# A change to a kernel

A Trainium2 kernel in Tile. Each change is traced through the code before it is run; then its result is given, and at the end why.

## The inputs

From the reference program:

~~~python
D_MODEL = 1024
BATCH = 1
SEQ = 256
DEPTH = 2
GRID_W = 64
CTX_LEN = 256
EPS = 1e-6
SSD_INNER = 1024
SSD_HEAD_DIM = 64
SSD_HEADS = SSD_INNER // SSD_HEAD_DIM
SSD_GROUPS = 4
SSD_HPG = SSD_HEADS // SSD_GROUPS
SSD_STATE = 128
SSD_CONV = 5
SSD_CHUNK = 128
SSD_CONV_DIM = SSD_INNER + 2 * SSD_GROUPS * SSD_STATE
ROPE_FREQS = SSD_STATE // 4
ROPE_BASE = 10000.0
NA_HEAD_DIM = 64
NA_WIDTH = 512
NA_HEADS = NA_WIDTH // NA_HEAD_DIM
NA_ROWS = 8
NA_COLS = 16
GM_WIDTH = 512
GM_GROUPS = 8
GM_GROUP_DIM = GM_WIDTH // GM_GROUPS
GM_CHUNK = 128
N_BRANCH = 3
FFN_HIDDEN = ((8 * D_MODEL + 3 * 256 - 1) // (3 * 256)) * 256
IN_SIZES = (SSD_INNER, SSD_CONV_DIM, 2 * SSD_HEADS, 3 * NA_WIDTH, 2 * GM_WIDTH, N_BRANCH * D_MODEL)
IN_WIDTH = sum(IN_SIZES)
kernel_name = 'hybrid_ssd_natten_gmlp_dit_block'
_first_inputs = setup_inputs
_narrow_inputs = setup_inputs
~~~

The reference program's inputs, by name, type and shape:

~~~text
x: float32 [1, 256, 1024]
c: float32 [1, 1024]
ctx: float32 [1, 256, 1024]
c_ctx: float32 [1024]
w_mod: float32 [2, 1024, 6144]
b_mod: float32 [2, 6144]
norm1: float32 [2, 1024]
w_in: float32 [2, 1024, 8736]
b_gate: float32 [2, 3072]
conv_w: float32 [2, 5, 2048]
conv_b: float32 [2, 2048]
a_log: float32 [2, 2, 16]
dt_bias: float32 [2, 2, 16]
d_skip: float32 [2, 16]
ssd_norm: float32 [2, 1024]
q_norm: float32 [2, 64]
k_norm: float32 [2, 64]
rpb: float32 [2, 8, 15, 31]
gm_norm: float32 [2, 512]
w_spatial: float32 [2, 8, 128, 128]
b_spatial: float32 [2, 8, 128]
w_branch_ssd: float32 [2, 1024, 1024]
w_branch_na: float32 [2, 512, 1024]
w_branch_gm: float32 [2, 512, 1024]
w_out: float32 [2, 1024, 1024]
norm2: float32 [2, 1024]
w_ffn_in: float32 [2, 1024, 5632]
w_ffn_out: float32 [2, 2816, 1024]
~~~

## The kernel

This version passes the check below. Parts that the changes do not touch are left out, as marked.

~~~python
from contextlib import ExitStack
import numpy as np
import concourse.bass as bass
import concourse.tile as tile
from concourse import mybir
from concourse._compat import with_exitstack
F32 = mybir.dt.float32
F32R = mybir.dt.float32r
BF16 = mybir.dt.bfloat16
AF = mybir.ActivationFunctionType
ALU = mybir.AluOpType
AX = mybir.AxisListType
MUL, ADD, SUB, MAX, MIN = ALU.mult, ALU.add, ALU.subtract, ALU.max, ALU.min
D = 1024
EPS = 1e-6
NL = 2
TOK = 512
NH = 158
FF = 22
NEG = -1.0e30
P_BMOD, P_N1, P_N2, P_BG, P_CB, P_CW, P_SN, P_GN, P_QN, P_KN, P_DS = (
    0, 48, 56, 64, 88, 104, 184, 192, 196, 197, 198)
NPV = 206
C_GT, C_LE, C_LT, C_GE, C_ONE, C_ID, C_MF, C_MB = (128 * i for i in range(8))
C_COS = 1024
C_SIN = 1280
C_ROW = 1536
C_BS = 1568
C_SP = 1600
NC_ = 1604
N_T = 61
N_W = 5
LA = 2
N_WARM = 34
N_Y = (2, 3)
R_SSD = (1.0, 1.0)
R_ATT = (0.85, 0.8)
R_MOD0 = 0.0
R_MOD = 0.48
R_MODF = 0.7
K_LOW = (4, 4)
DT = 0.5
F_A = 0.5
F_B = 1.0
A_T = (2, 3)
A_P = (4, 5)
KT = 4
R_SEL = 0
M_SEL = 2
L_SEL = 1
N_ST = 5
DT_Y = (5, 5)
L_W = (1, 1)
L_Y = (2, 2)
L_S = (1, 1)
G0 = (3, 3)
G1 = (2, 2)
A_N = (0.5, 0.5)
A_S = (0.5, 0.5)
C_A = (0, 0)
C_B = (1.0, 1.0)
C_C = (2.0, 2.0)
C_D = (0.5, 0.5)
C_E = (0.5, 0.5)
C_F = (0.5, 0.5)
D_0 = (2, 2)
D_1 = (3, 3)
Q_0 = (1, 1)
Q_1 = (0, 0)
Q_2 = (3, 3)
L_G = (4, 4)
Z_S = (1.0, 1.0)
Y_S = (0.5, 0.5)
M_S = (0.5, 0.5)
G_S = (0.5, 0.5)
F_LAG = (3, 3)
@with_exitstack
def kernel_body(ctx: ExitStack, tc: tile.TileContext, a, out):
    nc = tc.nc
    ctx.enter_context(tc.manual_schedule())
    PE, ACT, DVE, SP = nc.tensor, nc.scalar, nc.vector, nc.sync
    cpool = ctx.enter_context(tc.tile_pool(name="const", bufs=1))
    lpool = ctx.enter_context(tc.tile_pool(name="layer", bufs=2))
    tpool = ctx.enter_context(tc.tile_pool(name="t", bufs=N_T))
    rpool = ctx.enter_context(tc.tile_pool(name="raw", bufs=5))
    wpool = ctx.enter_context(tc.tile_pool(name="w", bufs=N_W))
    spool = ctx.enter_context(tc.tile_pool(name="small", bufs=6))
    pspool = ctx.enter_context(tc.tile_pool(name="ps", bufs=8, space=bass.MemoryType.PSUM))
    dpool = ctx.enter_context(tc.tile_pool(name="dram", bufs=1, space=bass.MemoryType.DRAM))
    cnt = [0]
    def nm(s):
        cnt[0] += 1
        return f"{s}{cnt[0]}"
    def T(s="t", dt=F32):
        return tpool.tile([128, TOK], dt, tag="t", name=nm(s))
    def S(s="s"):
        return pspool.tile([128, 512], F32, tag="p", name=nm(s))
    def small(w, tag, bufs=None):
        return spool.tile([128, w], F32, tag=tag, name=nm(tag), bufs=bufs)
    def mm(o, l, r, start=True, stop=True):
        PE.matmul(o, l, r, start=start, stop=stop)
    cst = cpool.tile([128, NC_], F32, name="cst")
    csil = cpool.tile([128, 2, D], F32, name="csil")
    csT = cpool.tile([128, 8, 32], F32, name="csT")
    scr = cpool.tile([128, D], BF16, name="scr")
    pv, rw = {}, {}
    def load_params(l):
        pv[l] = lpool.tile([128, NPV], F32, tag="pv", name=nm("pv"))
        rw[l] = lpool.tile([128, 64], F32, tag="rw", name=nm("rw"), bufs=1)
        SP.dma_start(out=pv[l], in_=a["pv"][l])
        SP.dma_start(out=rw[l], in_=a["rows"][l])
    epsb = cpool.tile([128, 1], F32, name="epsb")
    DVE.memset(epsb, EPS)
    eps4 = cpool.tile([128, 1], F32, name="eps4")
    DVE.memset(eps4, 4.0 * EPS)
    eps64 = cpool.tile([128, 1], F32, name="eps64")
    DVE.memset(eps64, 64.0 * EPS)
    idb = cpool.tile([128, 128], BF16, name="idb")
    mfb = cpool.tile([128, 256], BF16, name="mfb")
    sel = cpool.tile([128, 32], F32R, name="sel")
    selp = cpool.tile([128, 2, 2, 64], F32R, name="selp")
    lom = cpool.tile([128, 1], F32, name="lom")
    ident = cst[:, C_ID:C_ID + 128]
    ones = cst[:, C_ONE:C_ONE + 128]
    def U(c):
        return cst[:, c:c + 128]
    modr, modA1, modA2, modg1 = {}, {}, {}, {}
    def mod_new(l):
        modr[l] = lpool.tile([128, 48, 2], F32, tag="modr", name=nm("modr"))
        DVE.memset(modr[l], 0.0)
        modA1[l] = lpool.tile([128, 8, 2], F32, tag="modA1", name=nm("modA1"))
        modA2[l] = lpool.tile([128, 8, 2], F32, tag="modA2", name=nm("modA2"))
        modg1[l] = lpool.tile([128, 8, 2], F32, tag="modg1", name=nm("modg1"))
    def mod_fin(l, g, both):
        v0 = 0 if both else 1
        sl = modr[l][:, g * 8:(g + 1) * 8, v0:2]
        bm = pv[l][:, P_BMOD + g * 8:P_BMOD + g * 8 + 8].unsqueeze(2).to_broadcast([128, 8, 2 - v0])
        DVE.tensor_tensor(sl, sl, bm, ADD)
        if g in (1, 4):
            nrm = P_N1 if g == 1 else P_N2
            dst = (modA1 if g == 1 else modA2)[l][:, :, v0:2]
            DVE.scalar_tensor_tensor(
                dst, sl, 1.0, pv[l][:, nrm:nrm + 8].unsqueeze(2).to_broadcast([128, 8, 2 - v0]), ADD, MUL)
        if g == 2:
            DVE.tensor_scalar(modg1[l][:, :, v0:2], sl, 0.5, None, MUL)
    def mod_gen(items):
        seq = [(l, g * 8 + i, both) for l, g, both in items for i in range(8)]
        raws = []
        def load(n):
            l, ft, _ = seq[n]
            r = rpool.tile([128, D], F32, tag="raw", name=nm("wm"))
            SP.dma_start(out=r, in_=a["wmod"][l, ft])
            raws.append(r)
        load(0)
        yield
        for n, (l, ft, both) in enumerate(seq):
            for v in (1, 0) if both else (1,):
                DVE.scalar_tensor_tensor(scr, raws[n], 1.0, csil[:, v, :], MUL, MUL,
                                         accum_out=modr[l][:, ft, v:v + 1])
                if v and both:
                    yield
            if n + 1 < len(seq):
                load(n + 1)
            if ft % 8 == 7:
                mod_fin(l, ft // 8, both)
            yield
    class Stream:
        def __init__(self):
            self.raw, self.w = {}, {}
            self.nl = self.nh = self.ns = 0
            self.ahead = 0
        def load_to(self, n):
            while self.nl <= min(n, NL * NH - 1):
                r = rpool.tile([128, 1024], F32, tag="raw", name=nm("wr"))
                SP.dma_start(out=r, in_=a["ws"][self.nl])
                self.raw[self.nl] = r
                self.nl += 1
        def high(self, n):
            while self.nh <= min(n, NL * NH - 1):
                i = self.nh
                self.load_to(i)
                hi = wpool.tile([128, 1024], F32R, tag="hi", name=nm("hi"))
                lo = wpool.tile([128, 1024], F32R, tag="lo", name=nm("lo"))
                ACT.copy(hi, self.raw[i])
                self.w[i] = (hi, lo)
                self.w.pop(i - 12, None)
                self.nh += 1
        def low(self, n):
            while self.ns <= min(n, NL * NH - 1):
                i = self.ns
                self.high(i)
                hi, lo = self.w[i]
                DVE.tensor_tensor(lo, self.raw.pop(i), hi, SUB)
                self.ns += 1
                self.load_to(i + self.ahead)
        def get(self, idx, n=1, la=LA):
            h, k = divmod(idx, 8)
            self.high(h + la)
            self.low(h + la - (k < K_LOW[h // NH] and la > 0))
            hi, lo = self.w[h]
            return hi[:, k * 128:(k + n) * 128], lo[:, k * 128:(k + n) * 128]
    ws = Stream()
    pos = [0]
    def mm3(ps, wh, wl, ah, al, start, stop):
        mm(ps, wh, ah, start, False)
        mm(ps, wh, al, False, False)
        mm(ps, wl, ah, False, stop)
    def gemm(acts, c0, c1=512, la=LA):
        nk = len(acts)
        ps = S("g")
        for k, (ah, al, b) in enumerate(acts):
            wh, wl = ws.get(pos[0] + k, la=la)
            mm3(ps[:, c0:c1], wh, wl, ah[:, c0 - b:c1 - b], al[:, c0 - b:c1 - b], k == 0, k == nk - 1)
            if k % KT == KT - 1 or k == nk - 1:
                tick((k % KT + 1) / 4 * (c1 - c0) / 512)
        pos[0] += nk
        return ps
    def gemm_group(acts, nk, n, ranges, kmajor, pl=None, tk=True):
        pl = [S("g") for _ in range(n)]
        for r, (c0, c1) in enumerate(ranges):
            for k in range(nk):
                ah, al, b = acts(k, r)
                for m in range(n):
                    wh, wl = ws.get(pos[0] + (k * n + m if kmajor else m * nk + k),
                                    la=LA if kmajor else 1)
                    mm3(pl[m][:, c0:c1], wh, wl, ah[:, c0 - b:c1 - b], al[:, c0 - b:c1 - b], k == 0, k == nk - 1)
                if tk:
                    tick(n / 4 * (c1 - c0) / 512)
        pos[0] += nk * n
        return pl
    queues = {"ssd": [], "att": [], "mod": []}
    rate = {"ssd": 1.0, "att": 1.0, "mod": 0.3}
    debt = {"ssd": 0.0, "att": 0.0, "mod": 0.0}
    def step(q, n=1):
        while n > 0 and queues[q]:
            try:
                next(queues[q][0])
                n -= 1
            except StopIteration:
                queues[q].pop(0)
    def drain(q):
        while queues[q]:
            step(q)
    now = [0.0]
    pending = []
    def later(dt, fn):
        if dt:
            pending.append((now[0] + dt, fn))
        else:
            fn()
    def flush():
        while pending:
            pending.sort(key=lambda z: z[0])
            pending.pop(0)[1]()
    def tick(f=1.0):
        now[0] += f
        for z in sorted((z for z in pending if z[0] <= now[0] + 1e-6), key=lambda z: z[0]):
            pending.remove(z)
            z[1]()
        for q in ("ssd", "att", "mod"):
            debt[q] += rate[q] * f
            n = int(debt[q] + 1e-6)
            debt[q] -= n
            step(q, n)
    def split_act(src, c0, s, dt=None):
# ... lines 266 to 268 left out
        else:
            hi, lo = T(s + "h", F32R), T(s + "l", F32R)
        def low():
            DVE.tensor_tensor(lo, src[:, c0:], hi, SUB)
        def high():
            ACT.copy(hi, src[:, c0:])
            later(dt, low)
        later(dt, high)
        return hi, lo, c0
    dummy = cpool.tile([128, 1], F32, name="dummy")
    def table(func):
        ACT.activation(dummy, epsb, func)
    class SumSq:
        def __init__(self):
            self.acc, self.last, self.rs = T("acc"), None, None
        def add(self, src, k, c0, c1, dt=None):
            if k == 0:
                sq = self.acc
            elif k == 7:
                sq = self.last = self.last if self.last is not None else T("sq")
            else:
                sq = T("sq")
            def square():
                ACT.activation(sq[:, c0:c1], src[:, c0:c1], AF.Square)
                later(dt, total)
            def total():
                if 0 < k < 7:
                    DVE.tensor_tensor(self.acc[:, c0:c1], self.acc[:, c0:c1], sq[:, c0:c1], ADD)
            later(dt, square)
        def root(self, c0, c1, scale, bias):
            i0, i1 = c0 // 128, c1 // 128
            ps, self.st = S(), small(4, "rst")
            for i in range(i0, i1):
                sl = slice(i * 128, i * 128 + 128)
                mm(ps[:, i:i + 1], self.acc[:, sl], ones[:, 0:1], True, False)
                mm(ps[:, i:i + 1], self.last[:, sl], ones[:, 0:1], False, True)
            ACT.activation(self.st[:, i0:i1], ps[:, i0:i1], AF.Sqrt, scale=scale, bias=bias)
            DVE.reciprocal(self.st[:, i0:i1], self.st[:, i0:i1])
        def spread(self, c0, c1):
            if self.rs is None:
                self.rs = S("rs")
            for i in range(c0 // 128, c1 // 128):
                mm(self.rs[:, i * 128:i * 128 + 128], self.st[:, i:i + 1].to_broadcast([128, 128]), ident)
            return self.rs
    class MakeH:
        def __init__(self, x, rs, A, l, sh, h, c0, c1, b):
            self.v = x, rs, A, l, sh, h, c0, c1, b
            self.k, self.low = 0, None
        def to(self, k):
            x, rs, A, l, sh, h, c0, c1, b = self.v
            while self.k <= min(k, 7):
                k_ = self.k
                t = T("hx")
                hi, lo = (z[:, c0 - b:c1 - b] for z in h[k_][0:2])
                v = c0 // 256
                s = modr[l][:, sh * 8 + k_, v:v + 1]
                DVE.scalar_tensor_tensor(t[:, c0:c1], x[k_][:, c0:c1], A[l][:, k_, v:v + 1], rs[:, c0:c1], MUL, MUL)
                ACT.activation(hi, t[:, c0:c1], AF.Identity, bias=s)
                if self.low:
                    self.low()
                self.low = lambda lo=lo, t=t, hi=hi, s=s: DVE.scalar_tensor_tensor(lo, t[:, c0:c1], s, hi, ADD, SUB)
                self.k += 1
            if k >= 7 and self.low:
                self.low()
                self.low = None
    ALL, LAT, CTX = (0, 512), (256, 512), (0, 256)
    lat = slice(256, 512)
    class Scaled:
        def __init__(self, x, A, l, sh):
            self.v = x, A, l, sh
            self.y = []
        def add(self, dt=None):
            x, A, l, sh = self.v
            k = len(self.y)
            hi, lo = T("yh", F32R), T("yl", F32R)
            s, c = A[l][:, k, 1:2], modr[l][:, sh * 8 + k, 0:2]
            ACT.copy(hi[:, 256:258], c)
            def high():
                ACT.activation(hi[:, 0:256], x[k][:, lat], AF.Identity, scale=s)
                later(dt, low)
            def low():
                DVE.tensor_tensor(lo[:, 256:258], c, hi[:, 256:258], SUB)
                DVE.scalar_tensor_tensor(lo[:, 0:256], x[k][:, lat], s, hi[:, 0:256], MUL, SUB)
            later(dt, high)
            self.y.append((hi, lo, 0))
        def root(self, rs):
            self.rs = T("rsb")
            ACT.copy(self.rs[:, lat], rs[:, lat])
            return rs
        def norm(self, ps):
            t, c = T("yn"), small(1, "yc")
            DVE.tensor_copy(c, ps[:, 257:258])
            DVE.tensor_tensor(t[:, lat], ps[:, 0:256], self.rs[:, lat], MUL)
            return t, c
    mod_new(0)
    SP.dma_start(out=csT, in_=a["cT"])
    x = []
    for k in range(8):
        t = T("x")
        SP.dma_start(out=t, in_=a["xT"][:, k, :])
        x.append(t)
    for i0, i1 in ((C_ONE, C_MF), (C_ROW, C_BS)):
        SP.dma_start(out=cst[:, i0:i1], in_=a["cst"][:, i0:i1])
    DVE.memset(scr, 0.0)
    ps = S()
    for _ in range(N_WARM):
        mm(ps, scr[:, 0:128], scr[:, 0:512])
    ACT.activation(csT, csT, AF.Silu)
    table(AF.Sqrt)
    sqn = SumSq()
    for k in range(8):
        sqn.add(x[k], k, *ALL)
    wm1 = {}
    def start_load(k):
        wm1[k] = [T("wm") for _ in range(4)]
        for i, t in enumerate(wm1[k]):
            SP.dma_start(out=t, in_=a["wm1"][k, i])
    for k in range(N_ST):
        if k % 2 == 0:
            ws.load_to(k // 2)
        start_load(k)
        if k == 0:
            load_params(0)
    bm1 = cpool.tile([128, 8], F32, name="bm1")
    DVE.tensor_scalar(bm1, pv[0][:, P_BMOD + 8:P_BMOD + 16], 1.0, None, ADD)
    h = [(T("hh", F32R), T("hl", F32R), 0) for _ in range(8)]
    prow = {}
    def start_rows(k):
        ps = S()
        for c in range(8):
            q = c % 4
            mm(ps[32 * q:32 * q + 32, 0:256], csT[:, c, :], wm1[k][c // 2][:, (c % 2) * 256:(c % 2) * 256 + 256],
               c < 4, c >= 4)
        wm1.pop(k)
        prow[k] = T("rows")
        ACT.copy(prow[k][:, 0:256], ps[:, 0:256])
    def start_mod(k):
        ps, rows = S(), prow.pop(k)
        for i in (0, 1):
            mm(ps[:, 2 * i:2 * i + 2], rows[:, i * 128:i * 128 + 128], cst[:, C_ROW:C_ROW + 2])
        sh, A = modr[0][:, k, :], modA1[0][:, k, :]
        DVE.tensor_scalar(A, ps[:, 2:4], bm1[:, k:k + 1], pv[0][:, P_N1 + k:P_N1 + k + 1], ADD, MUL)
        DVE.tensor_scalar(sh, ps[:, 0:2], pv[0][:, P_BMOD + k:P_BMOD + k + 1], None, ADD)
        for v in (0, 1):
            sl = slice(v * 256, (v + 1) * 256)
            DVE.tensor_scalar(x[k][:, sl], x[k][:, sl], A[:, v:v + 1], sh[:, v:v + 1], MUL, ADD)
    def start_high(k):
        ACT.copy(h[k][0], x[k])
    def start_low(k):
        DVE.tensor_tensor(h[k][1], x[k], h[k][0], SUB)
    ws.high(0)
    sqn.root(0, 512, 1.0 / D, epsb)
    ws.low(0)
    rs = sqn.spread(0, 512)
    start_rows(0)
    pl = [S("g") for _ in range(4)]
    DVE.tensor_tensor(x[0], x[0], rs, MUL)
    start_mod(0)
    start_rows(1)
    start_high(0)
    DVE.tensor_tensor(x[1], x[1], rs, MUL)
    start_low(0)
    start_mod(1)
    start_high(1)
    for s in range(2, 10):
        if s + N_ST - 2 < 8:
            start_load(s + N_ST - 2)
            if (s + N_ST) % 2 == 0:
                ws.load_to((s + N_ST - 2) // 2)
        if s + N_ST - 2 >= 8:
            ws.load_to(min(s + N_ST - 6, 7))
        for m in range(4):
            if m == R_SEL and s < 8:
                start_rows(s)
            if m == 1:
                if s < 9:
                    start_low(s - 1)
                if s < 8:
                    DVE.tensor_tensor(x[s], x[s], rs, MUL)
            if m == M_SEL and s < 8:
                start_mod(s)
                start_high(s)
            if m == L_SEL and s % 2 == 1:
                ws.low((s - 1) // 2)
            wh, wl = ws.get((s - 2) * 4 + m, la=0 if s < 7 else 1)
            mm3(pl[m], wh, wl, h[s - 2][0], h[s - 2][1], s == 2, s == 9)
    pos[0] += 32
    ws.ahead = 3
    x = None
    xmid = dpool.tile([128, 8, TOK], F32, name="xmid")
    xend = dpool.tile([128, 8, 256], F32, name="xend")
    hctx = []
    for l in range(NL):
        last = l == NL - 1
        c0 = 256 if last else 0
        t0 = c0 // 128
        P = pv[l]
        def pcol(c, n=1):
            return P[:, c:c + n]
        DVE.tensor_scalar(pcol(P_BG, 120), pcol(P_BG, 120), 0.5, None, MUL)
        if last:
            def acts(k, r):
                if k == 7:
                    flush()
                if k == 2:
                    sqn.root(0, 512, 1.0 / D, epsb)
                elif k == 4:
                    rs = ysc.root(sqn.spread(0, 512))
                    hlat.append(MakeH(x, rs, modA1, 1, 0, h, 256, 512, 0))
                    hctx[:] = [MakeH(x, rs, modA1, 1, 0, h, 0, 256, 0)]
                if k >= 4:
                    if k % 2 == 0:
                        ws.low(pos[0] // 8 + (k + 4) // 2)
                    hlat[0].to((k - 4) * 2 + 1)
                return ysc.y[k]
            hlat = []
            pl = gemm_group(acts, 8, 4, ((0, 258),), True)
        u = []
        for i in range(4):
            if last:
                t, c = ysc.norm(pl[i])
                ACT.activation(t[:, lat], t[:, lat], AF.Gelu_apprx_tanh, bias=c)
            else:
                t = T("u")
                ACT.activation(t, pl[i], AF.Gelu_apprx_tanh)
            u.append(t)
        if not last:
            SP.dma_start(out=cst[:, 0:C_ONE], in_=a["cst"][:, 0:C_ONE])
            SP.dma_start(out=cst[:, C_MF:C_ROW], in_=a["cst"][:, C_MF:C_ROW])
            SP.dma_start(out=cst[:, C_BS:NC_], in_=a["cst"][:, C_BS:NC_])
            DVE.tensor_copy(idb, ident)
            DVE.tensor_copy(mfb, cst[:, C_MF:C_MF + 256])
            DVE.tensor_scalar(sel, cst[:, C_ROW:C_ROW + 32], -1.0, None, MUL)
            DVE.tensor_copy(selp, cst[:, C_SP:C_SP + 4].rearrange("p (a b) -> p a b", a=2).unsqueeze(3).to_broadcast(
                [128, 2, 2, 64]))
            DVE.tensor_reduce(out=lom, in_=cst[:, C_ROW + 4:C_ROW + 8], op=ADD, axis=AX.X)
            DVE.tensor_scalar(lom, lom, -1.0, None, MUL)
        def token_major(n0, evac, between=()):
            p0 = pos[0]
            pos[0] += 16
            between = list(between)
            for tp in range(n0 // 2, 2):
                ps = S("g")
                for i in (0, 1):
                    tt = tp * 2 + i
                    o = ps[:, i * 256:i * 256 + 256]
                    sl = slice(tt * 128, tt * 128 + 128)
                    for k in range(8):
                        wh, wl = ws.get(p0 + 2 * k, 2)
                        ah, al, _ = h[k]
                        mm(o, ah[:, sl], wh, k == 0, False)
                        mm(o, ah[:, sl], wl, False, False)
                        mm(o, al[:, sl], wh, False, k == 7)
                    tick()
                for i in (0, 1):
                    evac(tp * 2 + i, ps[:, i * 256:i * 256 + 256])
                if between:
                    between.pop(0)()
        ygm = []
        def gmlp():
            for _ in range(G0[l]):
                yield
            for j in range(4):
                ps = S()
                for i in range(t0, 4):
                    for q in (0, 1):
                        g = 2 * j + q
                        mm(ps[64 * q:64 * q + 64, i * 128:i * 128 + 128], vg[i][:, g * 64:g * 64 + 64],
                           wst[g // 4][:, (g % 4) * 128:(g % 4) * 128 + 128])
                y = T("gy")
                n = 4 - t0
                DVE.scalar_tensor_tensor(
                    y[:, c0:].rearrange("p (c t) -> p c t", t=128),
                    ps[:, c0:].rearrange("p (c t) -> p c t", t=128), pcol(P_GN + j),
                    bsb[:, j * 128:j * 128 + 128].unsqueeze(1).to_broadcast([128, n, 128]), MUL, ADD)
                DVE.tensor_tensor(y[:, c0:], y[:, c0:], u[j][:, c0:], MUL)
                ygm.append(split_act(y, c0, "yg", G_S[l]))
                for _ in range(G1[l]):
                    yield
        Bt, Ct, xs = [], [], []
        def conv(ps, m, b0):
            acc = T("xbc")
            pv3 = ps[:, b0:].rearrange("p (s t) -> p s t", t=256)
            av3 = acc[:, b0:].rearrange("p (s t) -> p s t", t=256)
            w = lambda j: pcol(P_CW + m * 5 + j)
            ACT.activation(acc[:, b0:], ps[:, b0:], AF.Identity, scale=w(2), bias=pcol(P_CB + m))
            def taps(*js):
                for j in js:
                    d = j - 2
                    o0, o1 = max(0, -d), 256 - max(0, d)
                    DVE.scalar_tensor_tensor(av3[:, :, o0:o1], pv3[:, :, o0 + d:o1 + d], w(j),
                                             av3[:, :, o0:o1], MUL, ADD)
            later(C_A[l], lambda: taps(0, 1))
            later(C_B[l], lambda: taps(3, 4))
            def silu():
                th = T("ct")
                ACT.activation(th[:, b0:], acc[:, b0:], AF.Tanh)
                later(C_D[l], lambda: finish(th))
            def finish(th):
                DVE.scalar_tensor_tensor(acc[:, b0:], th[:, b0:], 1.0, acc[:, b0:], ADD, MUL)
                if m >= 8:
                    later(C_E[l], lambda: rope(acc))
            later(C_C[l], silu)
            return acc
        def rope(t):
            sw = T("sw")
            for q in range(4):
                ACT.copy(sw[32 * q:32 * q + 32, 0:256], t[32 * (q ^ 1):32 * (q ^ 1) + 32, lat])
            DVE.tensor_tensor(t[:, lat], t[:, lat], cst[:, C_COS:C_COS + 256], MUL)
            def turned():
                DVE.tensor_tensor(sw[:, 0:256], sw[:, 0:256], cst[:, C_SIN:C_SIN + 256], MUL)
                DVE.tensor_tensor(t[:, lat], t[:, lat], sw[:, 0:256], ADD)
            later(C_F[l], turned)
        dtr = T("dtr")
        def dt_gemm():
            ps = S("g")
            for k0 in (0, 4):
                for p in (0, 1):
                    for q in range(4):
                        k = k0 + q
                        mm(ps[32 * q:32 * q + 32, :], wdt[:, k * 32:k * 32 + 32], h[k][p].bitcast(F32),
                           k0 + p == 0, k0 + p == 5)
            ACT.copy(dtr, ps)
        def conv_tile(i):
            b = c0 if 4 <= i < 8 else 0
            ps = gemm(h, b)
            (Bt if i < 4 else Ct if i < 8 else xs).append(conv(ps, (8 + i) % 16, b))
        dtt = lpool.tile([128, 4, 32], F32, tag="dtt", name=nm("dtt"), bufs=1)
        nF = lpool.tile([128, 2, 2, 2, 2, 16], F32, tag="nF", name=nm("nF"), bufs=1)
        eS = lpool.tile([128, 2, 2, 16], F32, tag="eS", name=nm("eS"), bufs=1)
        Rt = {}
        def dt_gen():
            for _ in range(D_0[l]):
                yield
            ps = S()
            for i in range(4):
                mm(ps[:, i * 32:(i + 1) * 32], dtr[:, i * 128:(i + 1) * 128], cst[:, C_ROW:C_ROW + 32])
            W = T("dtw")
            raw, e, s, s2 = (W[:, i * 128:i * 128 + 128] for i in range(4))
            W2 = T("dtw")
            p, dn = W2[:, 0:128], W2[:, 128:256]
            A = W2[:, 256:288]
            r3 = raw.rearrange("p (i h) -> p i h", h=32)
            DVE.tensor_tensor(r3, ps[:, 0:128].rearrange("p (i h) -> p i h", h=32),
                              rw[l][:, 0:32].unsqueeze(1).to_broadcast([128, 4, 32]), ADD)
            DVE.scalar_tensor_tensor(e, raw, -1.0, raw, MUL, MIN)
            yield
            yield
            ACT.activation(e, e, AF.Exp)
            ACT.activation(A, rw[l][:, 32:64], AF.Exp)
            DVE.tensor_scalar(dn, e, 2.0, None, ADD)
            DVE.reciprocal(dn, dn)
            DVE.tensor_tensor(s, e, dn, MUL)
            DVE.tensor_tensor(s2, s, s, MUL)
            cs = [2.0 / (2 * k + 1) for k in range(1, 9)]
            DVE.tensor_scalar(p, s2, cs[7], None, MUL)
            for c in cs[6::-1]:
                DVE.scalar_tensor_tensor(p, p, c, s2, ADD, MUL)
            DVE.scalar_tensor_tensor(p, p, 2.0, s, ADD, MUL)
            dflat = dtt.rearrange("p i h -> p (i h)")
            DVE.scalar_tensor_tensor(dflat, raw, 0.0, p, MAX, ADD)
            aa, na = W2[:, 384:512], T("na")
            a3 = aa.rearrange("p (i h) -> p i h", h=32)
            n3 = na[:, 0:128].rearrange("p (i h) -> p i h", h=32)
# ... lines 633 to 678 left out
            R, RA = T("R", F32R), T("RA", F32R)
# ... lines 680 to 693 left out
        def ssd_due():
            clock[0] += 1
            due.sort(key=lambda z: z[0])
            while due and due[0][0] <= clock[0]:
                due.pop(0)[1]()
        def ssd_group(g):
# ... lines 700 to 739 left out
            def states():
                ps = S()
                for st in (0, 1):
                    mm(ps, xt0[st][:, 256:384], xw[st], st == 0, st == 1)
                ACT.copy(state, ps)
            due.append((clock[0] + L_S[l], states))
            def xtok(s_, st, hh):
                if s_ == 0:
                    return xt0[st][:, hh * 64:hh * 64 + 64]
                return xt1[:, st * 256 + hh * 64:st * 256 + hh * 64 + 64]
# ... lines 750 to 765 left out
            def weights(s_, hd, ef, eb):
                W = T("W")
# ... lines 768 to 770 left out
                STT = DVE.scalar_tensor_tensor
# ... lines 772 to 780 left out
            def yout(s_, pr, W, ex):
                ps = S()
                for st in (0, 1):
                    for q in (0, 1):
                        mm(ps[64 * q:64 * q + 64, 0:256], xtok(s_, st, 2 * pr + q),
                           W[q][:, st * 256:st * 256 + 256], st == 0, st == 1)
                xx = xs[2 * g + pr][:, s_ * 256:s_ * 256 + 256]
                DVE.scalar_tensor_tensor(xx, xx, pcol(P_DS + 2 * g + pr), ps[:, 0:256], MUL, ADD)
                if s_:
                    DVE.tensor_tensor(xx, xx, ex[:, 0:256], ADD)
                    DVE.tensor_tensor(xx, xx, ex[:, 256:512], ADD)
            def carried(pr):
                pa, pc = S(), S()
                mm(pa, selp[32 * g:32 * g + 32, pr].rearrange("k a b -> k (a b)"), Rt["A"][32 * g:32 * g + 32, :])
                for d in (0, 1):
                    mm(pc[:, d * 256:d * 256 + 256],
                       state[:, d * 256 + pr * 128:d * 256 + pr * 128 + 128], Ct[g][:, lat])
                ex = T("ex")
                ACT.activation(ex, pa, AF.Exp)
                due.append((clock[0] + 1, lambda: DVE.tensor_tensor(ex, ex, pc, MUL)))
                return ex
# ... lines 802 to 811 left out
        def ssd_end():
            while due:
                yield
                ssd_due()
            queues["att"].append(attention())
# ... lines 817 to 827 left out
        def qk_tile(j, kind):
            b = 0 if kind == "k" else c0
            ps = gemm(h, b)
            t, sq = T(kind), T("sq")
            ACT.copy(t[:, b:], ps[:, b:])
            ACT.activation(sq[:, b:], ps[:, b:], AF.Square)
            qsq[kind, j] = sq
            qk[kind, j] = t
# ... lines 836 to 877 left out
                def rest():
                    ACT.copy(Q[o, c0:], q[p, c0:])
                    DVE.tensor_tensor(K[o], k[p], K[p].bitcast(F32), SUB)
                    DVE.tensor_tensor(lo[p, c0:], q[p, c0:], Q[p, c0:].bitcast(F32), SUB)
# ... lines 882 to 886 left out
            def bias_load(hd):
                for n in (2 * hd, 2 * hd + 1):
                    biases[n] = ring[n % 4]
                    SP.dma_start(out=ring[n % 4][:, 256:512], in_=a["rpb"][l, n // 2, n % 2])
            def product(ps, hd, q0, n):
                Q, lo, K, p = st[hd]
                mm(ps, Q[:, q0:q0 + 128], K[:, 0:n], True, False)
                mm(ps, lo[p, q0:q0 + 128], K[p, 0:n], False, True)
# ... lines 895 to 906 left out
                def rest():
                    DVE.reciprocal(st_[:, 6:8], st_[:, 4:6])
                    for qt in (0, 1):
                        DVE.tensor_scalar(pr[qt], pr[qt], st_[:, 6 + qt:7 + qt], None, MUL)
# ... lines 911 to 924 left out
                def rest():
                    DVE.reciprocal(st_[:, 6:8], st_[:, 4:6])
                    for qt in (0, 1):
                        sl = slice(qt * 256, qt * 256 + 256)
                        DVE.tensor_scalar(p[:, sl], p[:, sl], st_[:, 6 + qt:7 + qt], None, MUL)
# ... lines 930 to 944 left out
            def pv_out(s_, j, pts):
                ps = S()
                nk = 4 if s_ else 2
                for kt in range(nk):
                    for q in (0, 1):
                        hd = 2 * j + q
                        mm(ps[64 * q:64 * q + 64, 0:256], va[kt][:, hd * 64:hd * 64 + 64],
                           pts[q][kt // 2][:, (kt % 2) * 256:(kt % 2) * 256 + 256], kt == 0, kt == nk - 1)
                hi, lo, b = yna[j]
                sl = slice(s_ * 256 - b, s_ * 256 + 256 - b)
                ACT.copy(hi[:, sl], ps[:, 0:256])
                DVE.tensor_tensor(lo[:, sl], ps[:, 0:256], hi[:, sl], SUB)
# ... lines 957 to 987 left out
        def vg_half(half):
            def ev(i, o):
                ACT.activation(vg[i][:, half * 256:half * 256 + 256], o, AF.Gelu_apprx_tanh)
                if half:
                    sq = T("sq")
                    ACT.activation(sq, vg[i], AF.Square, accum_out=gss[:, i:i + 1])
                elif last:
                    hctx[0].to((i - 2) * 4 + 3)
            token_major(t0, ev)
        rate.update(ssd=R_SSD[l], att=1.0, mod=R_MOD0)
# ... lines 998 to 1010 left out
        def v_half(half, between):
            def ev(i, o):
                ACT.copy(va[i][:, half * 256:half * 256 + 256], o)
            token_major(0, ev, between)
# ... lines 1015 to 1031 left out
        def gate_tile(br, m):
            ps = gemm(h, c0)
            th = T("th")
            ACT.activation(th[:, c0:], ps[:, c0:], AF.Tanh, scale=0.5, bias=pcol(P_BG + br * 8 + m))
            return th
        def branch_tile(acts, th, m, first):
            ps = gemm(acts, c0)
            if first:
                mixed.append(T("mix"))
                DVE.scalar_tensor_tensor(mixed[m][:, c0:], th[:, c0:], 1.0, ps[:, c0:], ADD, MUL)
            else:
                DVE.scalar_tensor_tensor(th[:, c0:], th[:, c0:], 1.0, ps[:, c0:], ADD, MUL)
                DVE.tensor_tensor(mixed[m][:, c0:], mixed[m][:, c0:], th[:, c0:], ADD)
        def gated_branch(br, acts, first, lag, ready=None, done=None):
            th = {}
            for m in range(8 + lag):
                if m < 8:
                    th[m] = gate_tile(br, m)
                if m == lag and ready:
                    ready()
                if m >= lag:
                    branch_tile(acts, th.pop(m - lag), m - lag, first)
                    if done:
                        done(m - lag)
# ... lines 1056 to 1066 left out
        def ssd_norm():
            yield
            yield
            sqy.root(c0, 512, 1.0 / D, eps4)
            table(AF.Tanh)
            yield
            rs = sqy.spread(c0, 512)
            yield
            for j in range(8):
                DVE.scalar_tensor_tensor(xs[j][:, c0:], xs[j][:, c0:], pcol(P_SN + j), rs[:, c0:], MUL, MUL)
                yssd.append(split_act(xs[j], c0, "ys", Y_S[l]))
                yield
        def na_ready():
            drain("att")
            flush()
            queues["ssd"].append(ssd_norm())
        rate.update(ssd=1.0)
        gated_branch(1, yna, False, F_LAG[l], ready=na_ready)
        mx = []
        def ssd_ready():
            drain("ssd")
            flush()
        def mix_done(m):
            mx.append(split_act(mixed[m], c0, "mx", M_S[l] if m < 7 else None))
            if m == 6:
                ws.low(pos[0] // 8 + 3)
        gated_branch(0, yssd, False, 1, ready=ssd_ready, done=mix_done)
        h = None
        flush()
        table(AF.Sqrt)
        x2, sq2 = [], SumSq()
        for m in range(8):
            xm = T("xm")
            if not last:
                SP.dma_start(out=xm, in_=a["xT"][:, m, :])
            else:
                SP.dma_start(out=xm[:, lat], in_=xend[:, m, :])
            x2.append(xm)
        def residual(xm, ps, gcol, m, r0, r1, sq, turn=False, dt=None):
            for v in (1, 0) if turn else (0, 1):
                if v * 256 < r0 or v * 256 >= r1:
                    continue
                sl = slice(v * 256, v * 256 + 256)
                DVE.scalar_tensor_tensor(xm[:, sl], ps[:, sl], gcol(m, v), xm[:, sl], MUL, ADD)
            if sq:
                sq.add(xm, m, r0, r1, dt)
        def g1(m, v):
            return modg1[l][:, m, v:v + 1]
        h2 = []
        for k in range(8):
            if last:
                t = T("hp", F32R)
                h2.append((t[:, 0:256], t[:, 256:512], 256))
            else:
                h2.append((T("hh", F32R), T("hl", F32R), 0))
        pl = gemm_group(lambda k, r: mx[k], 8, 3, ((c0, 512),), False)
        for m in range(3):
            residual(x2[m], pl[m], g1, m, c0, 512, sq2)
        ysc = Scaled(x2, modA2, l, 3)
        for m in range(3, 8):
            ps = gemm(mx, c0)
            residual(x2[m], ps, g1, m, c0, 512, sq2, m == 7, dt=DT if m < 7 else None)
            for _ in range(2 if m < 6 else 1):
                ysc.add(DT if m < 7 else None)
        drain("mod")
        def acts2(k, r):
            if k == 1:
                sq2.root(c0, 512, 1.0 / D, epsb)
                table(AF.Silu)
            elif k == 3:
                rs = ysc.root(sq2.spread(c0, 512))
                hctx.append(MakeH(x2, rs, modA2, l, 3, h2, 256, 512, c0))
                if not last:
                    hctx.append(MakeH(x2, rs, modA2, l, 3, h2, 0, 256, 0))
            elif k > 3:
                hctx[-1].to(k - 4)
            if k in (2, 5):
                ws.low(pos[0] // 8 + 2 + k // 4)
            if k == 7:
                flush()
            return ysc.y[k]
        def swiglu(pa, pb, r0, r1, scaled, st):
            s, t = st
            if scaled:
                (ta, ca), (tb, cb) = (ysc.norm(p) for p in (pa, pb))
                ACT.activation(s[:, r0:r1], ta[:, r0:r1], AF.Silu, bias=ca)
                later(F_A, lambda: DVE.scalar_tensor_tensor(t[:, r0:r1], tb[:, r0:r1], cb, s[:, r0:r1], ADD, MUL))
            else:
                ACT.activation(s[:, r0:r1], pa[:, r0:r1], AF.Silu)
                DVE.tensor_tensor(t[:, r0:r1], s[:, r0:r1], pb[:, r0:r1], MUL)
            if r0 == c0:
                f.append(split_act(t, c0, "f", F_B if scaled else None))
        f = []
        hctx.clear()
        sts = []
        p0 = pos[0]
        for j in range(N_Y[l]):
            sts.append((T("s"), T("f")))
            if j == 0:
                pl = gemm_group(acts2, 8, 2, ((0, 258),), False)
            else:
                pl = []
                for i in (0, 1):
                    pl.append(gemm(ysc.y, 0, 258, LA if last else 1 - i))
                    hctx[-1].to(4 * j + 2 * i - 1)
            swiglu(*pl, 256, 512, True, sts[j])
        hctx[-1].to(7)
        ysc = None
        if not last:
            pos[0] = p0
            for j in range(N_Y[l]):
                pl = []
                for i in (0, 1):
                    pl.append(gemm(h2, 0, 256))
                    hctx[0].to(4 * j + 2 * i + 1)
                swiglu(*pl, 0, 256, False, sts[j])
            for i in range(8):
                SP.dma_start(out=xmid[:, i, :], in_=x2[i])
            load_params(l + 1)
            mod_new(l + 1)
            queues["mod"].append(mod_gen([(l, 5, True), (l + 1, 0, True), (l + 1, 1, True)]
                                         + [(l + 1, g, False) for g in (2, 3, 4, 5)]))
            rate.update(mod=R_MODF)
        for j in range(len(f), FF):
            pa = gemm(h2, c0)
            pb = gemm(h2, c0)
            swiglu(pa, pb, c0, 512, False, (T("s"), T("f")))
        h2 = None
        table(AF.Sqrt)
        def g2(m, v):
            return modr[l][:, 40 + m, v:v + 1]
        if not last:
            sqn = SumSq()
            xn = []
            def xload(m):
                xm = T("xr")
                SP.dma_start(out=xm, in_=xmid[:, m, :])
                xn.append(xm)
            xload(0)
            for m in range(8):
                if m == 7:
                    drain("mod")
                    ysc = Scaled(xn, modA1, l + 1, 0)
                    ps = S("g")
                    for k in range(FF):
                        wh, wl = ws.get(pos[0] + k)
                        mm3(ps, wh, wl, f[k][0], f[k][1], k == 0, k == FF - 1)
                        tick(0.25)
                        if k % 2 and 3 <= k < 17:
                            ysc.add(0.5)
                    pos[0] += FF
                else:
                    ps = gemm(f, 0)
                    xload(m + 1)
                residual(xn[m], ps, g2, m, 0, 512, sqn, m == 7)
                SP.dma_start(out=xend[:, m, :], in_=xn[m][:, lat])
            x = xn
            h = [(T("hh", F32R), T("hl", F32R), 0) for _ in range(8)]
            ysc.add()
        else:
            for m in range(8):
                ps = gemm(f, 256)
                o = T("o")
                DVE.scalar_tensor_tensor(o[:, lat], ps[:, lat], g2(m, 1), x2[m][:, lat], MUL, ADD)
                SP.dma_start(out=out[:, m, :], in_=o[:, lat])
def _constants():
    i = np.arange(128)
    t, s = i[:, None], i[None, :]
    c = np.zeros((128, NC_), np.float32)
    c[:, C_GT:C_GT + 128] = t > s
    c[:, C_LE:C_LE + 128] = t <= s
    c[:, C_LT:C_LT + 128] = t < s
    c[:, C_GE:C_GE + 128] = t >= s
    c[:, C_ONE:C_ONE + 128] = 1.0
    c[:, C_ID:C_ID + 128] = t == s
    c[:, C_MF:C_MF + 128] = np.where(t <= s, 0.0, NEG)
    c[:, C_MB:C_MB + 128] = np.where(t >= s, 0.0, NEG)
    for v in range(8):
        c[:, C_BS + v] = i // 64 == v % 2
    for v in range(4):
        c[:, C_SP + v] = (i % 32 < 8) & (i % 4 == v)
    tok = np.arange(256)
    fr = np.power(np.float32(10000.0), -np.arange(32, dtype=np.float32) / np.float32(32)).astype(np.float32)
    ang = np.where((i < 64)[:, None], (tok // 64)[None, :], (tok % 64)[None, :]).astype(np.float32) * fr[i % 32][:, None]
    c[:, C_COS:C_COS + 256] = np.cos(ang)
    c[:, C_SIN:C_SIN + 256] = np.sin(ang) * np.where((i // 32) % 2 == 0, -1.0, 1.0)[:, None]
    for v in range(32):
        c[:, C_ROW + v] = i % 32 == v
    return c
def _tiles(w):
    k, m = w.shape
    return w.reshape(k // 128, 128, m // 128, 128).transpose(2, 1, 0, 3)
def _layout(inp):
    f = {k: np.asarray(v) for k, v in inp.items()}
    A = {}
    xc = np.concatenate([f["ctx"][0], f["x"][0]], 0)
    A["xT"] = np.ascontiguousarray(xc.T.reshape(8, 128, TOK).transpose(1, 0, 2))
    A["cvec"] = np.ascontiguousarray(np.broadcast_to(np.stack([f["c_ctx"], f["c"][0]])[None], (128, 2, D)))
    A["cst"] = _constants()
    ct = np.zeros((128, 8, 32), np.float32)
    ct[:, :, 0] = f["c_ctx"].reshape(8, 128).T
    ct[:, :, 1] = f["c"][0].reshape(8, 128).T
    A["cT"] = ct
    w1 = f["w_mod"][0][:, 0:2 * D].reshape(4, 2, 128, 2, 8, 128)
    A["wm1"] = np.ascontiguousarray(w1.transpose(4, 0, 2, 1, 3, 5)).reshape(8, 4, 128, 512)
    A["wmod"] = np.ascontiguousarray(f["w_mod"].transpose(0, 2, 1)).reshape(NL, 48, 128, D)
    col = lambda v: v.reshape(-1, 128).T
    pvs, rows, wss, wdts, wst, bsb, rpb = [], [], [], [], [], [], []
    dup = np.arange(128) % 64
    tok = np.arange(256)
    r, c = tok // 64, tok % 64
    cs = np.clip(c - 8, 0, 48)
    ok = (c[None, :] >= cs[:, None]) & (c[None, :] < cs[:, None] + 16)
    ri = r[None, :] - r[:, None] + 7
    ci = np.clip(c[None, :] - c[:, None] + 15, 0, 30)
    for l in range(NL):
        p = np.zeros((128, NPV), np.float32)
        p[:, P_BMOD:P_BMOD + 48] = col(f["b_mod"][l])
        p[:, P_N1:P_N1 + 8] = col(f["norm1"][l])
        p[:, P_N2:P_N2 + 8] = col(f["norm2"][l])
        p[:, P_BG:P_BG + 24] = col(f["b_gate"][l])
        p[:, P_CB:P_CB + 16] = col(f["conv_b"][l])
        p[:, P_CW:P_CW + 80] = f["conv_w"][l].reshape(5, 16, 128).transpose(2, 1, 0).reshape(128, 80)
        p[:, P_SN:P_SN + 8] = col(f["ssd_norm"][l])
        p[:, P_GN:P_GN + 4] = col(f["gm_norm"][l])
        p[:, P_QN] = f["q_norm"][l][dup]
        p[:, P_KN] = f["k_norm"][l][dup]
        p[:, P_DS:P_DS + 8] = col(np.repeat(f["d_skip"][l], 64))
        pvs.append(p)
        rr = np.concatenate([f["dt_bias"][l].reshape(-1), f["a_log"][l].reshape(-1)])
        rows.append(np.broadcast_to(rr[None], (128, 64)))
        w = f["w_in"][l]
        z, xbc, dt, qkv, uv, gt = np.split(w, np.cumsum([1024, 2048, 32, 1536, 1024])[:5], axis=1)
        wdts.append(dt.reshape(8, 128, 32).transpose(1, 0, 2).reshape(128, 256))
        seq = []
        def feat(m):
            seq.append(_tiles(m).transpose(1, 0, 2, 3).reshape(128, -1, 1024).transpose(1, 0, 2))
        def toks(m):
            for j in range(m.shape[1] // 256):
                b = m[:, j * 256:(j + 1) * 256].reshape(2, 4, 128, 256).transpose(0, 2, 1, 3)
                seq.append(b.reshape(2, 128, 1024))
        def gated(g, wb, lag):
            gt_, bt_ = _tiles(g), _tiles(wb)
            parts = []
            for m in range(8 + lag):
                if m < 8:
                    parts.append(gt_[m].reshape(128, -1))
                if m >= lag:
                    parts.append(bt_[m - lag].reshape(128, -1))
            seq.append(np.concatenate(parts, 1).reshape(128, -1, 1024).transpose(1, 0, 2))
        ut = _tiles(uv[:, 0:512])
        seq.append(ut.transpose(1, 2, 0, 3).reshape(128, 4, 1024).transpose(1, 0, 2))
        toks(uv[:, 512:])
        for g in range(4):
            for j, i in enumerate((8 + g, 12 + g, 2 * g, 2 * g + 1)):
                feat(xbc[:, i * 128:i * 128 + 128])
                if g < 2:
                    i = (512, 0)[g] + j * 128
                    feat(qkv[:, i:i + 128])
                elif j == 0:
                    toks(qkv[:, 512 + g * 256:768 + g * 256])
        gated(gt[:, 2048:], f["w_branch_gm"][l], 1)
        feat(z)
        gated(gt[:, 1024:2048], f["w_branch_na"][l], F_LAG[l])
        gated(gt[:, 0:1024], f["w_branch_ssd"][l], 1)
        feat(f["w_out"][l])
        fi = _tiles(f["w_ffn_in"][l]).reshape(2, FF, 128, 1024).transpose(1, 0, 2, 3).reshape(2 * FF, 128, 1024)
        seq.append(fi)
        feat(f["w_ffn_out"][l])
        wss.append(np.concatenate(seq, 0))
        assert wss[-1].shape == (NH, 128, 1024)
        wst.append(f["w_spatial"][l].transpose(2, 0, 1).reshape(128, 1024))
        bb = np.repeat(f["b_spatial"][l], 64, axis=0).reshape(4, 128, 128)
        bsb.append(bb.transpose(1, 0, 2).reshape(128, 512))
        b = f["rpb"][l][:, ri, ci]
        b = np.where(ok[None], b, np.float32(NEG)).astype(np.float32)
        rpb.append(b.reshape(8, 2, 128, 256))
    for k, v in dict(pv=pvs, rows=rows, wdt=wdts, wsT=wst, bsb=bsb, rpb=rpb).items():
        A[k] = np.ascontiguousarray(np.stack(v))
    A["ws"] = np.ascontiguousarray(np.concatenate(wss, 0))
    return A
def _build(nc, arrays):
    aps = {k: nc.dram_tensor(f"in_{k}", v.shape, mybir.dt.from_np(v.dtype), kind="ExternalInput").ap()
           for k, v in arrays.items()}
    out = nc.dram_tensor("out_0", (128, 8, 256), F32, kind="ExternalOutput").ap()
    with tile.TileContext(nc) as tc:
        kernel_body(tc, aps, out)
def kernel(**inputs):
    import concourse.bacc as bacc
    from concourse.bass_utils import run_bass_kernel_spmd
    arrays = _layout(inputs)
    nc = bacc.Bacc("TRN2", target_bir_lowering=False, num_devices=1)
    _build(nc, arrays)
    r = run_bass_kernel_spmd(nc, [{f"in_{k}": v for k, v in arrays.items()}], core_ids=[0])
    o = r.results[0]["out_0"]
    return np.ascontiguousarray(o.transpose(2, 1, 0).reshape(1, 256, D))
~~~

## The check

Each version is built for the chip and then run in the instruction-level simulator with its race detector on. The run must end, and the outputs must be finite and agree with the reference within bounds. A version can fail by a data race, a semaphore race, a deadlock, NaN or inf, wrong values, a read of memory that it has not written, or a refusal by the build. The simulator fills memory that was never written with NaN and refuses most reads of bytes that still belong to an earlier tile. Tile gives a tile its slot at its first write; tiles of one tag take their slots in the order in which the code first writes them, while other ready work may be reordered; a deadlock over slots is found when the kernel is built. The race detector takes semaphore waits and drains, with what follows from them, as order. Queue order serves between TensorE's matmuls and transposes, except in the row-tile case below; on another engine it does not order a compute instruction's write after an earlier compute instruction's read, whatever the distance. It also counts as data races, when nothing orders them, two engines on one PSUM bank and 32-partition quadrant, reads included; two matmuls from different row tiles of one tiling mode into one bank and quadrant; and two Pool instructions in which different Q7 cores both read or both write the same 16 partitions, the cores being counted from each operand's start partition. A wait on an engine's compute instruction covers its earlier compute instructions. Most reads of SBUF or PSUM bytes last written under another tensor's name are refused, padding included.

## Change 1, to the kernel above

~~~diff
--- before.py
+++ after.py
@@ -48,6 +48,11 @@
 R_SEL = 0
 M_SEL = 2
 L_SEL = 1
+U_A = 17
+U_B = 21
+U_C = 2
+U_D = 3
+U_S = 4
 N_ST = 5
 DT_Y = (5, 5)
 L_W = (1, 1)
@@ -472,14 +477,14 @@
                     flush()
                 if k == 2:
                     sqn.root(0, 512, 1.0 / D, epsb)
-                elif k == 4:
+                elif k == U_S:
                     rs = ysc.root(sqn.spread(0, 512))
                     hlat.append(MakeH(x, rs, modA1, 1, 0, h, 256, 512, 0))
                     hctx[:] = [MakeH(x, rs, modA1, 1, 0, h, 0, 256, 0)]
-                if k >= 4:
-                    if k % 2 == 0:
-                        ws.low(pos[0] // 8 + (k + 4) // 2)
-                    hlat[0].to((k - 4) * 2 + 1)
+                if k in (U_C, U_D):
+                    ws.low(pos[0] // 8 + (4 if k == U_C else 5))
+                if k >= U_S:
+                    hlat[0].to((k - U_S + 1) * 8 // (8 - U_S) - 1)
                 return ysc.y[k]
             hlat = []
             pl = gemm_group(acts, 8, 4, ((0, 258),), True)
@@ -1214,6 +1219,8 @@
                         tick(0.25)
                         if k % 2 and 3 <= k < 17:
                             ysc.add(0.5)
+                        if k in (U_A, U_B):
+                            ws.low((pos[0] + FF) // 8 + (2 if k == U_A else 3))
                     pos[0] += FF
                 else:
                     ps = gemm(f, 0)
~~~

### Trace

1. The diff, hunk by hunk.
- Hunk 1 adds `U_A = 17`, `U_B = 21`, `U_C = 2`, `U_D = 3`, `U_S = 4`.
- Hunk 2, in `acts` of layer 1: `k == U_S` replaces `k == 4`; `ws.low` moves from k = 4, 6 to k = 2, 3; the argument of `hlat[0].to` is rewritten. Touched: tags "raw" (5 slots of `rpool`), "hi" and "lo" (5 slots each, `N_W`).
- Hunk 3, in the m == 7 loop of layer 0, adds `ws.low` at k = 17 and 21. Same tags; no PSUM tile, shape or semaphore changes.

2. Does `hlat[0].to` change? New argument (k−3)·8//4 − 1 for k = 4..7: 1, 3, 5, 7. Old argument (k−4)·2+1: 1, 3, 5, 7. Identical, and `hlat[0]` is appended at k = 4, before the call in the same trip.

3. Stream positions. The last eight gemms of layer 0 take 8·22 = 176 blocks = 22 stream tiles, 136..157, starting at block 1088. At m == 7, `pos[0]` = 1088 + 154 = 1242; after it 1264 = 158·8, which agrees with `NH = 158`. So hunk 3 calls `low(160)` at k = 17 and `low(161)` at k = 21. Hunk 2 has `pos[0] // 8` = 158: `low(162)` at k = 2, `low(163)` at k = 3. The old targets were 158+4 = 162 at k = 4 and 158+5 = 163 at k = 6: same tiles, earlier. `low` and `high` loop on `self.ns`/`self.nh`, so each tile is still converted once, in order, with the same operands (`ACT.copy(hi, self.raw[i])`, `DVE.tensor_tensor(lo, self.raw.pop(i), hi, SUB)`). Values and operand legality are unaltered; the open question is slots.

4. The rule for slots here, where the stream tiles are released in order: writing hi n or lo n needs the tile n−5 of that tag released, meaning all its matmuls done. `tc.manual_schedule()` is entered; the conservative reading is that each engine runs in program order. The question is whether a write of tile n is emitted before the last reader of tile n−5.

5. Loop m == 7 by hand. `get` does `high(h + 2)` and `low(h + 2 - (k < 4))`.
- k = 0: idx 1242, h = 155, kk = 2: high 157, low 156.
- k = 2: kk = 4: low 157.
- k = 6: idx 1248, h = 156: high 158. k = 10: low 158.
- k = 14: idx 1256, h = 157, kk = 0: high 159, low 158. Tile 156 was last read at k = 13.
- k = 17: idx 1259, after `mm3`: new `low(160)` emits lo 159, hi 160, lo 160. They need slots of tiles 154, 155, 155. Tile 155 was last read at k = 5. Live: 157..160, with 156 finished.
- k = 21: idx 1263, after `mm3`, the last read of 157: `low(161)` writes hi 161, lo 161 into the slots of tile 156, last read at k = 13.
Every slot is freed by matmuls already emitted; no cycle forms here.

6. Layer 1, `gemm_group(acts, 8, 4, ((0, 258),), True)`: index `pos[0] + k * n + m`, so tile 158 serves k = 0, 1; 159 serves k = 2, 3; 160 serves 4, 5; 161 serves 6, 7. `acts(k, r)` runs before the matmuls of trip k.
- k = 0, 1: `get` asks high 160 and low 159/160, already done.
- k = 2: `low(162)` needs the slots of 157, last read at k = 21 of layer 0.
- k = 3: `low(163)` needs the slots of 158. Its last reader is trip k = 1, m = 3 (idx 1271), emitted two trips earlier. Live: 159..163, exactly five, matching `bufs=N_W`.
- k = 4, 5: h = 160, high 162, done. k = 6, 7: h = 161, high 163, done. Nothing asks for 164 while 159 still has unemitted readers.
The matmuls of trip 1 need `ysc.y[1]` and tile 158, whose ACT and DVE writes stand earlier in program order than hi 163, apart from deferred ones checked in step 8.

7. Does `self.w.pop(i - 12, None)` drop a needed entry? At i = 163 it pops 151; the oldest still used is 159. Closed by the margin of eight.

8. Deferred work: can a matmul that frees a slot depend on a write emitted after the slot's new writer? `ysc.add(0.5)` runs at k = 3, 5, ..., 15, after `tick(0.25)`. For k = 15 the `high` fires two ticks later (k = 17, in `tick`, before `ws.low`), and `low` at k = 19. The eighth `ysc.add()` has `dt=None`, so `later` runs it at once. All of `ysc.y` is written before layer 1 starts. The `f` tiles predate the loop. The slot-freeing matmuls thus rest only on earlier instructions.

9. Tag "raw", shared with `mod_gen`. `drain("mod")` runs at the start of m == 7, so no "wm" tile is live in hunk 3. After the DVE subtract of tile i, `load_to(i + self.ahead)` with `ws.ahead = 3` loads i+3. In `low(160)`: lo 159 then load 162; lo 160 then load 163. Raw 163 takes the slot of raw 158, read at k = 10. `low(161)` loads 164 (slot of 159), `low(162)` loads 165, `low(163)` loads 166 (slot of 161, read at k = 21). At most four raws are live in five slots. Highest index 166 is under `NL * NH - 1` = 315. Whether left-out lines alter `ws.ahead` or queue another `mod_gen` in layer 1 is not printed; layer 0 already queues every group of l+1, and the state of `nl`, `nh`, `ns` at the end of the group (167, 164, 164) equals the old one, so later code sees no difference.

10. SP queue. The loads of 162..164 now come before `SP.dma_start(out=xend[:, m, :], ...)` for m = 7. They wait for raw slots released by ACT and DVE reads of 157..159, none of which depends on that store. The order closes without a cycle.

11. Neighbours on ACT and DVE, and races. At k = 2, `sqn.root` emits Sqrt and the reciprocal, then hi/lo 162 follow; at k = 3 hi/lo 163; at k = 4 `ACT.copy(self.rs[:, lat], ...)`. The moved instructions touch only "raw", "hi", "lo" in SBUF. Their order against PE reads is given by slot release and the semaphores Tile generates from tile accesses: hi 163 is written after the release of tile 158, which depends on all its accessors. The `lo` write reads `hi` of the same i, written by `self.high(i)` just before. Every byte of the [128, 1024] tiles is written under its own name before `get` hands it out. Removed: the calls at k = 4 and 6, whose waits move with the instructions.

12. Tag "t" and PSUM tag "p": no allocation is added or removed, and the order of their first writes is unchanged, since `MakeH.to` gets the same arguments. PE order is also unchanged, so written-bits behave as before.

13. Weighing. The change only advances four weight conversions. The riskiest new access is hi/lo 163 at k = 3, which fills all five slots; it is closed by `k * n + m` placing the last read of tile 158 in trip 1, before `acts(3, r)`. No fault follows from the printed lines, so a pass is expected, with a slot deadlock as the small remaining risk.

Verdict before the run: it passes the check (chance of passing: 93 in 100).

### Result

The version passed the check.

## Why change 1 passed

A near version read memory that it had not written, or went out of bounds:

~~~text
RuntimeError: Attempt to read data for sbuf tensor hl1655_8863 (id: 1300) accessed memory that's potentially conflicting with
  - sq1641_8847 (line 100, id: 1286)
~~~

From that version to this one:

~~~diff
--- before.py
+++ after.py
@@ -485,5 +485,5 @@
                     ws.low(pos[0] // 8 + (4 if k == U_C else 5))
                 if k >= U_S:
-                    hlat[0].to((k - U_S) * 8 // (8 - U_S))
+                    hlat[0].to((k - U_S + 1) * 8 // (8 - U_S) - 1)
                 return ysc.y[k]
             hlat = []
~~~

The weakest place is the rewritten argument `hlat[0].to((k - U_S + 1) * 8 // (8 - U_S) - 1)`. The deciding rule comes from the code of `MakeH.to`: it writes tiles up to `min(k, 7)` and defers each `lo` write to the next tile, so the last one is emitted only under `if k >= 7 and self.low`. For k = 4..7 the argument is 1, 3, 5, 7, as before the change, so columns 256:512 of all eight `hh`/`hl` pairs are written.

The near version has `(k - U_S) * 8 // (8 - U_S)`, giving 0, 2, 4, 6. The latent columns of `h[7]` (both tiles) and of the low tile of `h[6]` stay unwritten. No other printed line advances `hlat[0]`, and `hctx[0]` covers only 0:256. A later matmul over `h` then reads bytes left in the tag "t" slot by an earlier tile. The message shows this: hl1655_8863 conflicting with sq1641_8847. The counter in `nm` gives the index: the `T("sq")` of m == 7 is the last name drawn before the new `h`, so with sq1641 the low tile of `h[k]` is number 1643 + 2k, and hl1655 is the low tile of `h[6]`, which is read before `h[7]`.

The moved `ws.low` calls hold because tile 163 takes the slot of tile 158, last read in trip 1. Behaviour on a chip: not run.

The trace in hindsight. The forecast was right. Step 2 decided it: the arguments 1, 3, 5, 7 match the old ones, and the near version fails exactly where they differ. The step did not spell out that reaching 7 flushes the deferred low write. Steps 5 and 6 closed the slot risk. No step that bears on the verdict is false. The count of four conversions in step 13 leaves out lo 159, which moves from k = 18 to k = 17, and the load of 162 named in step 10 already came before the `xend` store in the old code. Step 9 rested partly on left-out lines (`ws.ahead`, the "mod" queue in layer 1), and step 4 assumed program order under `tc.manual_schedule()`. The successful build settles the slot deadlock left open in step 13.

To carry over. When a change rewrites the argument of an incremental writer such as `MakeH.to`, evaluate it for every trip. Confirm that the last call reaches the index that writes the final tile and flushes the deferred write.
